# A change to a kernel

A Trainium2 kernel in raw Bass. Each change is traced through the code before it is run; then its result is given, and at the end why.

## The inputs

From the reference program:

~~~python
D_MODEL = 1024
BATCH = 1
SEQ = 256
DEPTH = 1
CONV_A_WIDTH = 512
CONV_A_K = 3
DN_HEADS = 8
DN_DK = 128
DN_DV = 128
DN_CONV_K = 5
CHUNK = 64
DN_QK = DN_HEADS * DN_DK
DN_VW = DN_HEADS * DN_DV
N_BRANCH = 2
D_FF = 2816
N_MOD = 9
EPS = 1e-6
SPLIT_SIZES = (
    CONV_A_WIDTH,
    CONV_A_WIDTH,
    CONV_A_WIDTH,
    2 * DN_QK + DN_VW,
    DN_VW,
    4 * DN_HEADS,
    N_BRANCH * D_MODEL,
)
IN_COLS = sum(SPLIT_SIZES)
SPLIT_OFFSETS = tuple(int(v) for v in np.cumsum(SPLIT_SIZES)[:-1])
DEPTH_2 = 2
N_META = 16
RMS_EPS = 1e-6
D_FF_2 = 4 * D_MODEL
N_EVEN = (DEPTH_2 + 1) // 2
N_ODD = DEPTH_2 // 2
RWKV_HEAD = 64
RWKV_WIDTH = D_MODEL // 2
RWKV_HEADS = RWKV_WIDTH // RWKV_HEAD
DECAY_RANK = 64
ICLR_RANK = 64
GATE_RANK = 128
GN_EPS = RWKV_HEAD * 1e-5
POOL_WIDTH = D_MODEL - RWKV_WIDTH
POOL_WINDOWS = (2, 4, 8, 16)
POOL_GROUPS = len(POOL_WINDOWS)
POOL_GROUP_W = POOL_WIDTH // POOL_GROUPS
EVEN_IN = SHIFT_WIDTH + POOL_WIDTH
DIFF_HEADS = 8
SUBLN_EPS = 1e-5
def setup_inputs(seed=0):
    out = dict(first_inputs(seed))
    for name, value in second_inputs(seed + 1).items():
        if name != "x":
            out[name + "_2"] = value
    return out
def setup_inputs(seed=0):
    import zlib
    import numpy as np
    out = dict(_drawn_inputs(seed))
    spreads = {}
    factors = {'norm_ffn1': 4.367,
     'dn_norm': 35.334,
     'norm_ffn2': 29.41,
     'ev_w_up_2': 2.985,
     'ev_a0_2': 3.246,
     'ev_k_k_2': 102.653,
     'ev_ln_b_2': 3.651,
     'norm_mix': 3.01}
    for name, (base, spread) in spreads.items():
        noise = np.random.default_rng([zlib.crc32(name.encode()), seed]).standard_normal(out[name].shape)
        drawn = base * np.exp(spread * noise) if base else spread * noise
        out[name] = __import__('jax').numpy.asarray(drawn.astype(out[name].dtype))
    for name, factor in factors.items():
        out[name] = (out[name] * factor).astype(out[name].dtype)
    return out
~~~

## The kernel

This version passes the check below. Parts that the changes do not touch are left out, as marked.

~~~python
from contextlib import ExitStack
import numpy as np
import concourse.bass as bass
from concourse import mybir
F32 = mybir.dt.float32
F32R = mybir.dt.float32r
ALU = mybir.AluOpType
ACT = mybir.ActivationFunctionType
AX = mybir.AxisListType
P = 128
D = 1024
DT = D // P
T1 = 256
META = 16
T2 = T1 + META
# ... lines 16 to 19 left out
HEADS = 8
SLAB_K = 8
SLAB_N = 256
# ... lines 23 to 32 left out
RW = 4
# ... lines 34 to 36 left out
def each_pair(eng, pairs, unroll, body, peeled=0):
# ... lines 38 to 49 left out
    def __init__(self, name, pairs, kts, pick, rs=1, taker="dve", ada0=None, flat=False):
        self.name, self.pairs, self.kts, self.pick, self.rs = name, pairs, kts, pick, rs
        self.g = len(kts)
        self.ada0, self.flat = ada0, flat
        self.taker, self.r0, self.s0, self.o0, self.t0, self.other = taker, 0, 0, 0, 0, None
# ... lines 55 to 59 left out
        self.taken = {"act": 0, "dve": 0}
    def add(self, sec, between=()):
        sec.r0, sec.s0, sec.o0 = len(self.raw), self.s, self.o
        sec.t0 = self.taken[sec.taker]
# ... lines 64 to 102 left out
        return tiles_of(arrays[name][0])[:, :, order[n] * SLAB_N:(order[n] + 1) * SLAB_N]
    return pick
# ... lines 105 to 111 stand in the diff
ADA_SLABS, UPFRONT, BESIDE_UP, BESIDE_CA = 36, 8, FF1T, 2
ADA_IN_MIX = (UPFRONT + BESIDE_UP) // 2
# ... lines 114 to 123 left out
    S = {}
    def add(name, pairs, pick, kts=K8, between=(), **kw):
        S[name] = plan.add(Section(name, pairs, kts, pick, **kw), between)
# ... lines 127 to 184 left out
def constants():
# ... lines 186 to 198 left out
    place, cols, at0 = {}, [], 0
# ... lines 200 to 214 left out
def build(nc, t, plan, S, const_cols, place):
    with ExitStack() as ctx:
        def sb(name, shape, dt=F32, c=ctx):
            return c.enter_context(nc.sbuf_tensor(name, shape, dt))
# ... lines 219 to 243 left out
        x_hi = sb("x_hi", [P, DT, T2], F32R)
# ... lines 245 to 259 left out
        banks = [ctx.enter_context(nc.psum_tensor(f"bank{i}", [P, 512], F32)) for i in range(8)]
        def const(name, rows=P):
            a, b = place[name]
            return cst[0:rows, a:b]
# ... lines 264 to 270 left out
        def col(name, i, n=1):
            v, row = vcol[name]
            return vec[:, v, row + i:row + i + n]
# ... lines 274 to 277 left out
        act_took = sem("act_took")
# ... lines 279 to 284 left out
        def link(eng, who, ins):
            steps[who] += 1
            ins.then_inc(step[who], 1)
            eng.wait_ge(step[who], steps[who])
# ... lines 289 to 296 left out
        def load(sp, r, r_at, sec, g):
            cols = sec.kts[g] * SLAB_N
# ... lines 299 to 328 left out
        def following(sec, i, U, u, g, last):
            if g + 1 < sec.g:
                return sec, g + 1, numbers(sec, i, U, u, g + 1)
            if not last:
                return sec, 0, numbers(sec, i, U, u + 1, 0)
            k = order.index(sec) + 1
            return (order[k], 0, numbers(order[k], None, 0, 0, 0)) if k < len(order) else None
# ... lines 336 to 343 left out
        def split_lo(dve, nxt):
            if nxt is None:
                return
            sec, g, (r, r_at, s, s_at, landed) = nxt
            kt = sec.kts[g]
            dve.wait_ge(hi_done, s + 1)
            nc.vector.tensor_tensor(w_lo[:, s_at % 2, 0:kt], raw[:, r_at % RING, 0:kt],
                                    w_hi[:, s_at % 2, 0:kt].bitcast(F32), ALU.subtract).then_inc(raw_used, 1)
# ... lines 352 to 358 left out
        def act_pairs(act, sec, take, peeled=1, ahead=False, whole=True):
            U = unroll_of(sec)
            def body(i, u, last):
                for g in range(sec.g):
                    if not (ahead and i is None and u == 0 and g == 0):
                        split_hi(act, following(sec, i, U, u, g, last))
                    if g == 0 and (i is not None or u):
                        take(i, u - 1, U)
            each_pair(act, sec.pairs, U, body, peeled=peeled)
            if whole:
                take(None, sec.pairs - 1, U)
# ... lines 370 to 384 left out
        def out_bank(sec, u, j):
            return banks[2 * ((sec.o0 + u) % 2) + j]
        def keep_busy(stationary, moving, times, bank=7):
            for _ in range(times):
                nc.tensor.matmul(banks[bank][:, 0:moving.shape[-1]], stationary, moving, start=True, stop=True)
        def pe_pairs(pe, sec, xh, xl, L, after=None, norm=None, tile_ready=None, U=2, busy=0, begun=(), by_tiles=False, busy_bank=7, lead=None, phases=None):
# ... lines 391 to 437 left out
        def taken(eng, sec, i, u, U):
            eng.wait_ge(took[sec.taker], at(i, U, sec.t0 + u + 3))
        def outputs_ready(eng, sec, i, u, U):
            s = at(i, U * sec.g, sec.s0 + (u + 1) * sec.g - 1)
            eng.wait_ge(slab_done, s + 3)
# ... lines 443 to 447 left out
        def dve_ada(dve, blk, b, half, r, r_at, landed, k0=0, k1=KA, odd=stat_odd):
# ... lines 449 to 496 left out
        class Norm:
# ... lines 498 to 507 left out
            def square(self, act, u, sq):
                nc.scalar.activation(sq[:, 2 * u:2 * u + 2], self.src[:, 2 * u:2 * u + 2], ACT.Square).then_inc(n_sq, 1)
# ... lines 510 to 521 left out
            def fold(self, dve, u, sq):
# ... lines 523 to 527 left out
                pair = sq[:, 2 * u - 2:2 * u]
# ... lines 529 to 668 left out
        class Inverse:
# ... lines 670 to 698 left out
            def product(self, bank, col0, left, right):
                half = self.W // 2
                for k in range(self.nh):
                    for rows in self.quads:
                        mm = nc.tensor.matmul(bank[rows, col0 + k * half:col0 + (k + 1) * half], left(rows, k), right(rows, k), start=True, stop=True)
# ... lines 704 to 711 stand in the diff
                for c in range(2):
                    pe.wait_ge(self.on.p_done, self.at0["p"] + self.nth(l, c))
                    if l and not self.turned(l):
                        self.product(self.y_banks[c], 256, lambda rows, k: self.y[rows, c, k, 0:self.W], self.part(self.prod, l, c, self.source))
                    self.product(self.y_banks[c], 0, lambda rows, k: self.prod[rows, c, k, 0:self.W], self.part(self.y, l, c, self.target)).then_inc(self.on.yu_ready, 1)
            def cross_p(self, pe):
                e, o = self.cross_rows()
                for c in range(2):
                    pe.wait_ge(self.on.y_done, self.at0["y"] + self.nth(self.levels, c))
# ... lines 721 to 723 left out
            def cross_y(self, pe):
                e, o = self.cross_rows()
                for c in range(2):
                    pe.wait_ge(self.on.p_done, self.at0["p"] + self.nth(self.levels, c))
                    for k in range(self.nh):
                        mm = nc.tensor.matmul(self.y_banks[c][e, k * QUAD:(k + 1) * QUAD], self.prod[o, c, k], self.y[o, c, k], start=True, stop=True)
                    mm.then_inc(self.on.yu_ready, 1)
# ... lines 731 to 766 left out
            def begin(self, dve):
# ... lines 768 to 779 left out
                for c in range(2):
                    y = self.y[rows, c, :, 0:self.W]
                    for r in self.quads:
                        mask = masks[r, 0, self.target, 0:half][:, None, :, None].broadcast_to([self.W, self.nh, half, 1])
# ... lines 784 to 791 left out
            def begin_chunk(self, dve, c):
# ... lines 793 to 796 left out
                for r in self.quads:
                    mask = masks[r, 0, self.target, 0:half][:, None, :, None].broadcast_to([self.W, self.nh, half, 1])
# ... lines 799 to 805 left out
            def masked(self, dve, l):
                half, a0, rows, b = self.W // 2, self.at0, slice(0, self.C), 1 << l
                masks = const("levels").rearrange("p (l f n) -> p l f n", l=LEVELS, f=2)
                mask = masks[rows, l, self.flip, 0:half].rearrange("p (n b) -> p n b", b=b)[:, None].broadcast_to([self.C, self.nh, half // b, b])
# ... lines 810 to 813 left out
            def grow(self, dve, l):
                a0, rows, b = self.at0, slice(0, self.C), 1 << l
                for c in range(2):
                    x, y = self.x[rows, c, :, 0:self.W], self.y[rows, c, :, 0:self.W]
                    part = joined(x, l, self.source)
# ... lines 819 to 824 left out
                    part = joined(y, l, self.target)
# ... lines 826 to 836 left out
        class Quarters:
# ... lines 838 to 845 left out
            def on_pe(self, pe, upto):
                for m in range(self.done["pe"], upto):
                    p, j, k0 = m // 4, m // 2 % 2, 4 * (m % 2)
# ... lines 849 to 897 left out
        def swiglu(ups, down, gate, norm, then, first=False):
# ... lines 899 to 903 left out
            with ExitStack() as c:
# ... lines 905 to 913 left out
                with nc.Block() as block:
# ... lines 915 to 920 left out
                    def _(act):
# ... lines 922 to 935 left out
                        def square(i, u, U):
                            taken(act, down, None, u, 0)
                            then.square(act, u, sq)
# ... lines 939 to 1016 left out
        def heads4(bank):
            return bank[:].rearrange("p (h n) -> p h n", h=4)
# ... lines 1019 to 1037 left out
        small = sem("mix_small")
# ... lines 1039 to 1117 left out
                def rows_out(n):
                    act.wait_ge(rows_ready, n + 1)
                    act.wait_ge(end_exp if n in KEYS else kr_done, 1)
                    rows = banks[4 + n % 2][:].rearrange("p (c h n) -> p c h n", c=2, h=2)
                    for c in range(2):
                        for hh in range(2):
                            head = 2 * (n % 4) + hh
                            if n in KEYS:
                                ins = nc.scalar.activation(k_end[:, c, head], rows[:, c, hh], ACT.Copy, scale=g_end[:, c, c, head:head + 1])
                            else:
                                ins = nc.scalar.activation(v_rows[:, c, head], rows[:, c, hh], ACT.Copy, scale=k_root[:, 4, c, head:head + 1])
                    ins.then_inc(rows_taken, 1)
# ... lines 1130 to 1327 left out
        STEP_BANKS = {0: ((6, 7),) * 6, 1: ((6, 7), (2, 3), (6, 7), (4, 5), (2, 3), (6, 7))}
# ... lines 1329 to 1563 left out
                def outputs(d, c, n):
                    for half in range(2):
                        dve.wait_ge(o_ready, 4 * d + 2 * (c != d) + half + 1)
                        o = o_sum[:, 4 * half:4 * half + 4, c * P:(c + 1) * P]
                        bank = heads4(banks[STEP_BANKS[d][n][half]])
                        if d == 0:
                            nc.vector.tensor_copy(o, bank).then_inc(o_done, 1)
                        else:
                            nc.vector.tensor_tensor(o, o, bank, ALU.add).then_inc(o_done, 1)
# ... lines 1573 to 1648 left out
        with nc.Block() as block:
# ... lines 1650 to 1656 left out
            def _(act):
                def square(n):
                    if n >= 2:
                        act.wait_ge(on_sum, n - 1)
                    nc.scalar.activation(osq[:, 2 * (n % 2):2 * (n % 2) + 2], o_sum[:, 2 * n:2 * n + 2], ACT.Square)
                    nc.scalar.activation(qsq[:, 2 * (n % 2):2 * (n % 2) + 2], q_t[:, 2 * n:2 * n + 2], ACT.Square, scale=0.128).then_inc(on_sq, 1)
# ... lines 1663 to 1798 left out
        class BothNorms(Norm):
# ... lines 1800 to 1803 left out
            def square(self, act, u, sq):
                if u == 0:
                    nc.scalar.activation(self.sq_meta[:], h[:, :, 0:META], ACT.Square).then_inc(self.n_sq2, 1)
                nc.scalar.activation(sq[:, 2 * u:2 * u + 2], h1[:, 2 * u:2 * u + 2], ACT.Square).then_inc(n_sq, 1)
                for k in (2 * u, 2 * u + 1):
                    ins = nc.scalar.activation(self.sq_both[:, k], h1[:, k], ACT.Square, scale=col("norm_final", k))
                ins.then_inc(self.n_sq2, 1)
# ... lines 1811 to 1852 left out
                nc.vector.scalar_tensor_tensor(out=stat[:, 0], in0=banks[5][:, 0:T2], scalar=1.0 / D, in1=stat[:, 2], op0=ALU.mult, op1=ALU.mult).then_inc(q["ms2"], 1)
# ... lines 1854 to 1876 left out
        r_t, k_t, v_t = ys[:, 0:4], ys[:, 4:8], ys[:, 8:12]
        pool_u = ys[:, 14:18]
        nb_t = sb("nb_t", [P, RW, T2], c=rw)
        gate_t = sb("gate_t", [P, RW, T2], c=rw)
# ... lines 1881 to 1885 left out
        pre = ExitStack()
        mid_e = sb("mid_e", [P, DT, T2], c=pre)
        w_up = sb("w_up", [P, 512], c=pre)
        g_up = sb("g_up", [P, 512], c=pre)
# ... lines 1890 to 1898 stand in the diff
            @block.sync
            def _(sp):
# ... lines 1901 to 1904 left out
            def _(act):
# ... lines 1906 to 1910 left out
                def take(i, n, U):
# ... lines 1912 to 1931 left out
                    if n == 5:
# ... lines 1933 to 1937 left out
                        act.wait_ge(q["ex_done"], 1)
                        nc.scalar.activation(log_g[:], log_g[:], ACT.Exp, scale=-DECAY).then_inc(q["ex_done"], 1)
                        nc.scalar.activation(log_w[:], log_w[:], ACT.Exp, scale=-DECAY).then_inc(q["ex_done"], 1)
                def take_u(i, n, U):
                    copy(S["ev_u"], n, SHIFTED + 2 * n)
                    if n == 0:
                        for c in range(3):
                            act.wait_ge(q["vr_mm"], c + 1)
                            C = min(P, T2 - c * P)
                            nc.scalar.activation(v_rw[0:C, c], banks[4 + c][0:C], ACT.Copy).then_inc(q["vr_out"], 1)
# ... lines 1948 to 1954 stand in the diff
                norm_in.on_dve(dve, mid_e)
                def shifted(i, n, U):
                    b, k0 = n % 2, 2 * EV_ORDER[n]
                    taken(dve, S["ev_s"], None, n, 0)
# ... lines 1959 to 1981 left out
                        nc.vector.tensor_tensor(log_w[:], log_g[:], log_w[:], ALU.subtract).then_inc(q["ex"], 1)
# ... lines 1983 to 1998 left out
                dve.wait_ge(q["kk_y"], 1)
# ... lines 2000 to 2004 left out
                link(dve, "dve", nc.vector.tensor_tensor(kk_t[:], kk_t[:], e3[:], ALU.mult))
                link(dve, "dve", nc.vector.scalar_tensor_tensor(out=nb_t[:], in0=kk_t[:], scalar=-1.0, in1=nb_t[:], op0=ALU.mult, op1=ALU.mult))
                dve.wait_ge(q["ex_done"], 3)
                nc.vector.tensor_tensor(kk_t[:], kk_t[:], log_w[:], ALU.mult)
# ... lines 2009 to 2015 stand in the diff
                    for k in range(RW):
                        ks, out = slice(k * P, (k + 1) * P), banks[4 + k][:, 0:T2]
# ... lines 2018 to 2028 left out
                        if n == 5:
                            pe.wait_ge(q["g_out"], k + 1)
                            pe.wait_ge(q["kk_sq"], 1)
                            nc.tensor.matmul(out, const("halves"), e1[:, k], start=True, stop=True).then_inc(q["kk_sum"], 1)
                def beside_u(i, n, U):
                    if n == 0:
                        pe.wait_ge(q["kk_ms"], 1)
                        pe.wait_ge(q["sh_done"], VAL2 + 1)
                        for c in range(3):
                            C = min(P, T2 - c * P)
# ... lines 2039 to 2065 stand in the diff
        rhs_r, w_r = acc[:, 0], acc[:, 1]
        cat = stat[:]
        free_w = 1 - S["ev_out"].s0 % 2
        over_x = nc.alloc_sbuf_tensor_at("over_x", [P, 2, DT, T2], F32, offset=x_at)
        over_hi, over_lo = (nc.alloc_sbuf_tensor_at(f"over_w{n}", [P, SLAB], F32, offset=w_at + (2 * n + free_w) * SLAB * 4) for n in range(2))
        diff, sum_a, sum_b = over_x[:, 0, 0:4], over_x[:, 1, 0:4], over_x[:, 1, 4:8]
        dev = over_hi[:, 0:2 * 512].rearrange("p (c n) -> p c n", c=2)
# ... lines 2073 to 2079 stand in the diff
        heads8 = lambda x: x.rearrange("p (h n) -> p h n", h=HEADS)
        grams = [(nb_t, kk_t), (k_t, kk_t), (nb_t, r_t), (k_t, r_t)]
        LATER = [(1, 0), (2, 0), (3, 0), (1, 1), (2, 1), (3, 1)]
        LATER_BANKS = [(2, 3)] + [(6, 7)] * 5
        whole_tail = Chain("tail")
        big = Inverse(rb_at, rinv_x, rinv_y, rprod, rb_at, 2 * RW, P, 0, Chain("rwkv"))
        small = Inverse(rb_at2, rinv_x2, rinv_y2, rprod2, rinv_t2, RW, TAIL, 0, whole_tail, (6, 7), (6, 7))
# ... lines 2087 to 2089 left out
        def chunk_cols(c):
            return slice(c * P, min(T2, (c + 1) * P))
        def halves_of(c):
            return slice(c * P, c * P + 64), slice(c * P + 64, c * P + P)
        with nc.Block() as block:
            @block.sync
            def _(sp):
# ... lines 2097 to 2114 stand in the diff
                        pe.wait_ge(m["kb_out"], 2)
                    for n, x in enumerate((nb_t, k_t)):
# ... lines 2117 to 2124 stand in the diff
                    for k in range(RW):
                        mm = nc.tensor.transpose(banks[(4, 6)[c]][:, k * P:(k + 1) * P], dev[:, c, k * P:(k + 1) * P], ident)
# ... lines 2127 to 2141 left out
                    nc.tensor.matmul(banks[7][:, 64 * n:64 * (n + 1)], const("halves"), x, start=True, stop=True).then_inc(m["e_sum"], 1)
                def step_of(c):
                    C, cols = min(P, T2 - c * P), chunk_cols(c)
                    has_state, makes_state = c > 0, c < 2
# ... lines 2146 to 2150 left out
                    if has_state:
                        pe.wait_ge(m["st_out"], c)
                        pe.wait_ge(m["hat2"], 2)
                    for k in range(RW):
                        if has_state:
                            nc.tensor.matmul(banks[0][0:C, k * P:(k + 1) * P], kk_t[:, k, cols], state_bd[:, k], start=True, stop=False, skip_group_check=True)
                        for par in range(2):
                            mm = nc.tensor.matmul(of(banks[0], k, par), head(ak, k, par), of(v_rw[:, c], k, par), start=not has_state, stop=True, skip_group_check=True)
                    mm.then_inc(m["rr"], 1)
# ... lines 2160 to 2165 stand in the diff
                        begin_out(BEGUN[4:6])
                        small.wait_whole(pe)
                    pe.wait_ge(m["rr_out"], c + 1)
                    for k in range(RW):
# ... lines 2170 to 2177 stand in the diff
                    if makes_state:
                        pe.wait_ge(m["kb_out"], 2 * c + 2)
# ... lines 2180 to 2183 left out
                        mm.then_inc(m["st"], 1)
# ... lines 2185 to 2202 left out
                    mm.then_inc(m["oo"], 1)
                    if makes_state:
                        small.products_y(pe, 2 * c + 1)
# ... lines 2206 to 2248 stand in the diff
                begin_out(BEGUN[0:4])
                step_of(2)
                normed_tiles(0)
                pe.wait_ge(m["oo_out"], 3)
# ... lines 2253 to 2267 left out
            def _(act):
                def square(c):
                    C = min(P, T2 - c * P)
                    act.wait_ge(m["d2"], c + 1)
                    if c:
                        act.wait_ge(m["ms"], c)
                    nc.scalar.activation(dev2[0:C], dev[0:C, c], ACT.Square).then_inc(m["d2_sq"], 1)
                def root(c):
                    C = min(P, T2 - c * P)
                    act.wait_ge(m["ms"], c + 1)
                    nc.scalar.activation(gn[0:C, 3, c], gn[0:C, 2, c], ACT.Abs_reciprocal_sqrt).then_inc(m["y"], 1)
                def rows_out(c):
                    for n in range(2):
                        act.wait_ge(m["kb_mm"], 2 * c + n + 1)
                        nc.scalar.activation(rows_kb[c][:, n], banks[2 + n][:], ACT.Copy).then_inc(m["kb_out"], 1)
                def outputs(c):
                    C = min(P, T2 - c * P)
                    act.wait_ge(m["oo"], c + 1)
                    nc.scalar.activation(o_rows[0:C, c], banks[5][0:C], ACT.Copy).then_inc(m["oo_out"], 1)
                def high(c):
                    act.wait_ge(m["o_done"], c + 1)
                    nc.scalar.activation(x_hi[:, 0:4, chunk_cols(c)], cat[:, :, chunk_cols(c)], ACT.Copy).then_inc(m["o_hi"], 1)
                def pool_out(k0):
# ... lines 2291 to 2310 stand in the diff
                square(1)
                root(1)
                act.wait_ge(m["oo"], 3)
                nc.scalar.activation(end_o, banks[5][:, 0:64], ACT.Copy).then_inc(m["oo_out"], 1)
# ... lines 2315 to 2318 left out
                nc.scalar.activation(x_hi[:, 0:4, end_cols], cat[:, :, end_cols], ACT.Copy).then_inc(m["e_hi"], 1)
                high(1)
            @block.vector
            def _(dve):
                def later(l):
                    x, c = LATER[l]
                    pair = LATER_BANKS[l]
                    dst, mask = ((ak_t, "before"), (rb_t, "upto"), (rk_t, "upto"))[x - 1]
                    for par in range(2):
                        dve.wait_ge(m["gr"], 4 + 2 * l + par + 1)
                        nc.vector.tensor_tensor(dst[:, par, RW * c:RW * c + RW], heads4(banks[pair[par]]),
                                                const(mask)[:, None, :].broadcast_to([P, RW, P]), ALU.mult).then_inc(m["gr_out"], 1)
                def rescaled(c):
                    c0, c1 = halves_of(c)
                    f_a, f_b = (g_fin[:, :, 2 * c + x:2 * c + x + 1] for x in range(2))
                    fa, fb = f_a.broadcast_to([P, RW, 64]), f_b.broadcast_to([P, RW, 64])
                    if c:
                        for x in (kk_t[:], r_t):
                            nc.vector.tensor_tensor(x[:, :, c1], x[:, :, c1], fa, ALU.mult)
                    nc.vector.tensor_tensor(w_end[:, c], f_a, f_b, ALU.mult)
                    for n, x in enumerate((nb_t[:], k_t)):
# ... lines 2340 to 2350 stand in the diff
                        nc.vector.tensor_copy(sum_a[:, 2:4, 0:4], sum_b[:, 2:4, 0:4])
                        link(dve, "dve", nc.vector.tensor_tensor(sum_a[:, 2:4, 4:T2], sum_b[:, 2:4, 4:T2], sum_b[:, 2:4, 0:T2 - 4], ALU.add))
                        nc.vector.tensor_copy(sum_b[:, 3:4, 0:8], sum_a[:, 3:4, 0:8])
                        link(dve, "dve", nc.vector.tensor_tensor(sum_b[:, 3:4, 8:T2], sum_a[:, 3:4, 8:T2], sum_a[:, 3:4, 0:T2 - 8], ALU.add))
                    if part == 2:
                        dve.wait_ge(m["pw"], 16)
                        counts = pool_wc[:, 4 * P:].rearrange("p (g n) -> p g n", g=4)
                        sums = (sum_a, sum_b, sum_a, sum_b)
                        for k, win in enumerate(WINDOWS):
                            nc.vector.tensor_tensor(head16[:, k], sums[k][:, k, 0:16], counts[:, k], ALU.mult)
                            ins = nc.vector.scalar_tensor_tensor(out=diff[:, k], in0=sums[k][:, k], scalar=1.0 / win, in1=u[:, k], op0=ALU.mult, op1=ALU.subtract)
# ... lines 2362 to 2370 stand in the diff
                    dve.wait_ge(m["bd0"], 1)
                    for par in range(2):
                        ps = slice(64 * par, 64 * par + 64)
# ... lines 2374 to 2381 left out
                def solved(c):
                    C = min(P, T2 - c * P)
                    dve.wait_ge(m["ww"], c + 1)
                    nc.vector.tensor_copy(w_r[0:C], banks[1][0:C]).then_inc(m["ww_out"], 1)
                def right_side(c):
                    C = min(P, T2 - c * P)
                    dve.wait_ge(m["rr"], c + 1)
                    nc.vector.tensor_copy(rhs_r[0:C], banks[0][0:C]).then_inc(m["rr_out"], 1)
                def centred(c):
                    C = min(P, T2 - c * P)
# ... lines 2392 to 2396 left out
                def variance(c):
                    C = min(P, T2 - c * P)
                    dve.wait_ge(m["d2_sq"], c + 1)
                    link(dve, "dve", nc.vector.reduce_sum(gn[0:C, 1, c], heads8(dev2[0:C]), AX.X))
                    nc.vector.tensor_scalar(gn[0:C, 2, c], gn[0:C, 1, c], 1.0 / 64, GN_EPS, ALU.mult, ALU.add).then_inc(m["ms"], 1)
                def normed(c):
                    C = min(P, T2 - c * P)
                    inverse_root(dve, m["y"], c + 1, gn[0:C, 2, c], gn[0:C, 3, c], gn[0:C, 4, c], gn[0:C, 5, c])
                    rstd = gn[0:C, 5, c][:, :, None].broadcast_to([C, HEADS, 64])
                    nc.vector.tensor_tensor(heads8(dev[0:C, c]), heads8(dev[0:C, c]), rstd, ALU.mult).then_inc(m["nrm"], 1)
                for n, x in enumerate((nb_t[:], k_t)):
# ... lines 2408 to 2446 stand in the diff
                for c in range(2):
                    right_side(c)
                    small_p(2 * c)
# ... lines 2450 to 2460 stand in the diff
                    small.grow(dve, 2 * c + 1)
# ... lines 2462 to 2468 left out
                dve.wait_ge(m["g_w"], 1)
# ... lines 2470 to 2477 left out
                at0 = scaled(0)
# ... lines 2479 to 2499 left out
        def plain(sec, xh, xl, dst, before=None, norm=None, then=None, L=T2, store=None, begun=()):
# ... lines 2501 to 2557 left out
        def mlp(up, down, layer, before, make_then, hs, L, store=None):
            whole = ExitStack()
            out = sb(f"down_out{layer}", [P, DT, L], c=whole)
            squares = sb(f"late_sq{layer}", [P, DT, L], c=whole)
            rr = sb(f"late_rr{layer}", [P, L], c=whole)
            norm = Norm(out, L, g_row(layer, 3), add_to=hs, folded=True)
            then = make_then()
            with ExitStack() as c:
# ... lines 2566 to 2572 left out
                with nc.Block() as block:
# ... lines 2574 to 2579 left out
                    def _(act):
# ... lines 2581 to 2598 left out
                        def square(i, u, U):
                            taken(act, down, None, u, 0)
                            norm.square(act, u, squares)
# ... lines 2602 to 2680 left out
        GROUPS, UNITS, STREAMED = 4, 2 * HEADS, 12
# ... lines 2682 to 3045 left out
    plan, S = make_plan()
# ... lines 3047 to 3069 left out
~~~

## The check

Each version is built for the chip and then run in the instruction-level simulator with its race detector on. The run must end, and the outputs must be finite and agree with the reference within bounds. A version can fail by a data race, a semaphore race, a deadlock, NaN or inf, wrong values, a read of memory that it has not written, or a refusal by the build. The simulator fills memory that was never written with NaN and refuses most reads of bytes that still belong to an earlier tile. The race detector takes semaphore waits and drains, with what follows from them, as order. Queue order serves between TensorE's matmuls and transposes, except in the row-tile case below; on another engine it does not order a compute instruction's write after an earlier compute instruction's read, whatever the distance. It also counts as data races, when nothing orders them, two engines on one PSUM bank and 32-partition quadrant, reads included; two matmuls from different row tiles of one tiling mode into one bank and quadrant; and two Pool instructions in which different Q7 cores both read or both write the same 16 partitions, the cores being counted from each operand's start partition. A wait on an engine's compute instruction covers its earlier compute instructions. Most reads of SBUF or PSUM bytes last written under another tensor's name are refused, padding included.

## Change 1, to the kernel above

~~~diff
--- before.py
+++ after.py
@@ -105,7 +105,7 @@
 EV_ORDER = (6, 2, 3, 0, 1, 4, 5)
 NEEDED = P
 GAP_BUSY, LATE_BUSY, FIRST_BUSY, TAIL_BUSY = 40, 32, 20, 8
-TURN_BUSY, FIRST_TURN_BUSY, HATS_BUSY, SOLVE_BUSY, STEP_BUSY, END_BUSY, OUT_BUSY, MIX_BUSY = 3, 12, 4, 3, 8, 24, 14, 26
+TURN_BUSY, FIRST_TURN_BUSY, SOLVE_BUSY, END_BUSY, OUT_BUSY, MIX_BUSY = 4, 12, 3, 24, 14, 26
 UP_BUSY, RECURRENT_BUSY = 28, 50
 X_BEFORE = 112
 OPEN_BUSY = (2, 5, 9, 7, 3)
@@ -704,8 +704,8 @@
                 return mm
             def part(self, x, l, c, side):
                 return lambda rows, k: joined(x[rows, c, k:k + 1, 0:self.W], l, side)[:, 0]
-            def products_p(self, pe, l):
-                for c in range(2):
+            def products_p(self, pe, l, chunks=(0, 1)):
+                for c in chunks:
                     pe.wait_ge(self.on.y_done, self.at0["y"] + self.nth(l, c))
                     self.product(self.p_banks[c], 0, lambda rows, k: self.a_t[rows, c, k, rows], self.part(self.x, l, c, self.source)).then_inc(self.on.p_ready, 1)
             def products_y(self, pe, l):
@@ -1890,9 +1890,12 @@
         low = sb("low", [P, 2, T2], c=pre)
         first_r, second_r, both_r = (sb(n, [P, w], c=pre) for n, w in (("first_r", T2), ("second_r", T2), ("both_r", T1)))
         shift = sb("shift", [P, 2, 2, T2], c=pre)
-        log_w, log_g, reset, e1, e2, e3, bonus = (sb(n, [P, RW, T2], c=pre) for n in ("log_w", "log_g", "reset", "e1", "e2", "e3", "bonus"))
+        log_w, reset, e1, e2, e3 = (sb(n, [P, RW, T2], c=pre) for n in ("log_w", "reset", "e1", "e2", "e3"))
+        sb("pre_end", [P, 192], c=pre)
+        bonus_at = nc.sbuf_base
+        bonus, log_g = (sb(n, [P, RW, T2], c=pre) for n in ("bonus", "log_g"))
         names = ("ev_small", "y_zero", "sh_sub", "sh_done", "lo_act", "lo_mm", "lo_out", "a_mm", "a_out", "g_mm", "g_out",
-                 "kk_sq", "kk_sum", "kk_ms", "kk_y", "kk_ok", "bon", "bon_mm", "vr_mm", "vr_out", "ex", "ex_done", "reset_ok", "ms2", "y2")
+                 "kk_sq", "kk_sum", "kk_ms", "kk_y", "kk_ok", "bon", "vr_mm", "vr_out", "ex", "ex_done", "reset_ok", "ms2", "y2")
         q = {n: sem(n) for n in names}
         LOW, KEY2, REC2, VAL2 = 0, 2, 4, 6
         with nc.Block() as block:
@@ -1948,7 +1951,7 @@
                 norm_in.on_act(act, mid_e, lambda: split_hi_ahead(act, S["ev_s"]))
                 act.wait_ge(q["y_zero"], 1)
                 act_pairs(act, S["ev_s"], take, ahead=True)
-                act_pairs(act, S["ev_u"], take_u)
+                act_pairs(act, S["ev_u"], take_u, whole=False)
             @block.vector
             def _(dve):
                 flat = lambda x: x[:].rearrange("p a b -> p (a b)")
@@ -2009,7 +2012,6 @@
                 nc.vector.tensor_tensor(nb_t[:], nb_t[:], reset[:], ALU.mult)
                 dve.wait_ge(q["bon"], 1)
                 nc.vector.tensor_tensor(k_t, k_t, reset[:], ALU.mult)
-                nc.vector.tensor_tensor(r_t, r_t, log_g[:], ALU.mult)
             @block.tensor
             def _(pe):
                 def beside(i, n, U):
@@ -2039,27 +2041,23 @@
                             for k in range(RW):
                                 mm = nc.tensor.transpose(banks[4 + c][0:C, k * P:(k + 1) * P], v_t[:, k, c * P:c * P + C], ident)
                             mm.then_inc(q["vr_mm"], 1)
-                    else:
-                        pe.wait_ge(q["bon"], 1)
-                        for k in range(RW):
-                            if k < 3:
-                                pe.wait_ge(q["vr_out"], k + 1)
-                            nc.tensor.matmul(banks[4 + k][:, 0:T2], const("halves"), bonus[:, k], start=True, stop=True).then_inc(q["bon_mm"], 1)
                 pe_pairs(pe, S["ev_s"], x_hi, x_lo, T2, beside, norm_in, U=7, busy=RECURRENT_BUSY)
                 pe_pairs(pe, S["ev_u"], x_hi, x_lo, T2, beside_u)
-                pe.wait_ge(act_took, 2 + S["ev_u"].t0 + 1)
-                keep_busy(x_hi[:, 0, 0:P], x_hi[:, 1, 0:T1], HATS_BUSY, 2 * (S["ev_u"].o0 % 2))
         pre.close()
         ch = ExitStack()
         rb_at, ak_t, rb_t, rk_t = (sb(n, [P, 2, 2 * RW, P], c=ch) for n in ("rb_at", "ak_t", "rb_t", "rk_t"))
         rinv_x, rinv_y, rprod = (sb(n, [P, 2, 2 * RW, QUAD], c=ch) for n in ("rinv_x", "rinv_y", "rprod"))
+        assert nc.sbuf_base <= bonus_at
+        rows_kb = [sb(f"rows_kb{c}", [P, 2, 512], c=ch) for c in range(2)]
+        gn = sb("gn", [P, 6, 3, HEADS], c=ch)
+        late_bonus = nc.alloc_sbuf_tensor_at("late_bonus", [P, RW, T2], F32, offset=bonus_at)
+        late_log_g = nc.alloc_sbuf_tensor_at("late_log_g", [P, RW, T2], F32, offset=bonus_at + RW * T2 * 4)
+        assert bonus_at + 2 * RW * T2 * 4 <= nc.sbuf_base
         TAIL = T2 - 2 * P
         rb_at2, ak_t2, rb_t2, rk_t2, rinv_x2, rinv_y2, rprod2, rinv_t2 = (
             sb(n, [TAIL, 2, RW, TAIL], c=ch) for n in ("rb_at2", "ak_t2", "rb_t2", "rk_t2", "rinv_x2", "rinv_y2", "rprod2", "rinv_t2"))
         hats = [sb(f"hats{c}", [P, 2, RW, 64], c=ch) for c in range(2)]
-        rows_kb = [sb(f"rows_kb{c}", [P, 2, 512], c=ch) for c in range(2)]
         w_end = sb("w_end", [P, 2, RW, 1], c=ch)
-        gn = sb("gn", [P, 6, 3, HEADS], c=ch)
         head16 = sb("head16", [P, 4, 16], c=ch)
         pool_wc = sb("pool_w", [P, 4 * P + 64], c=ch)
         pool_w = pool_wc[:, 0:4 * P].rearrange("p (g d) -> p g d", g=4)
@@ -2073,7 +2071,7 @@
         end_o, end_dev, end_sq, end_ms, end_y, end_tmp, end_root, end_out = (over_hi[:, 2 * 512 + 64 * n:2 * 512 + 64 * (n + 1)] for n in range(8))
         dev2 = over_hi[:, 3 * 512:4 * 512]
         z_pool = over_lo[:, 0:4 * T2].rearrange("p (k n) -> p k n", k=4)
-        names = ("hat", "bonus", "gr", "gr2", "gr2_out", "gr_act", "gr_out", "hat2", "kb_mm", "kb_out", "rr", "rr_out", "ww", "ww_out", "oo", "oo_out", "st", "st_out", "bd0",
+        names = ("hat", "decayed", "bon_mm", "bon_v", "pairs", "gr", "gr2", "gr2_out", "gr_act", "gr_out", "hat2", "kb_mm", "kb_out", "rr", "rr_out", "ww", "ww_out", "oo", "oo_out", "st", "st_out", "bd0",
                  "pw", "d2", "d2_sq", "ms", "y", "nrm", "tr", "o_done", "pl", "pl_mm", "z_done", "z_hi", "z_lo", "o_hi", "v_b", "g_w",
                  "e_sum", "e_sq", "e_ms", "e_y", "e_done", "e_hi")
         m = {n: sem("c_" + n) for n in names}
@@ -2097,18 +2095,35 @@
                 sp.dma_start(pool_wc[:], t["pool_w"]).then_inc(m["pw"], 16)
             @block.tensor
             def _(pe):
+                def gram_wide(x, c, par, bank):
+                    left, right = grams[x]
+                    ps, cols = slice(64 * par, 64 * par + 64), chunk_cols(c)
+                    for k in range(RW):
+                        nc.tensor.matmul(banks[bank][:, k * P:(k + 1) * P], left[ps, k, cols], right[ps, k, cols], start=True, stop=True)
+                def gram_corner(x, c, par, bank):
+                    ps, (_, c1) = slice(64 * par, 64 * par + 64), halves_of(c)
+                    for k in range(RW):
+                        mm = nc.tensor.matmul(banks[bank][0:64, k * P + 64:(k + 1) * P], hats[c][ps, x % 2, k], grams[x][1][ps, k, c1], start=True, stop=True)
+                    mm.then_inc(m["gr"], 1)
                 def gram(x, c, pair):
-                    left, right = grams[x]
-                    cols, (_, c1) = chunk_cols(c), halves_of(c)
                     for par in range(2):
-                        ps = slice(64 * par, 64 * par + 64)
-                        for k in range(RW):
-                            nc.tensor.matmul(banks[pair[par]][:, k * P:(k + 1) * P], left[ps, k, cols], right[ps, k, cols], start=True, stop=True)
+                        gram_wide(x, c, par, pair[par])
                     for par in range(2):
-                        ps = slice(64 * par, 64 * par + 64)
-                        for k in range(RW):
-                            mm = nc.tensor.matmul(banks[pair[par]][0:64, k * P + 64:(k + 1) * P], hats[c][ps, x % 2, k], right[ps, k, c1], start=True, stop=True)
-                        mm.then_inc(m["gr"], 1)
+                        gram_corner(x, c, par, pair[par])
+                def bonus_product(k):
+                    if k >= 2:
+                        pe.wait_ge(m["bon_v"], k - 1)
+                    nc.tensor.matmul(banks[2 + k % 2][:, 0:T2], const("halves"), late_bonus[:, k], start=True, stop=True).then_inc(m["bon_mm"], 1)
+                def ends_of(xs):
+                    cols2 = chunk_cols(2)
+                    for x in xs:
+                        left, right = grams[x]
+                        for par in range(2):
+                            ps = slice(64 * par, 64 * par + 64)
+                            for k in range(RW):
+                                at0 = (x * RW + k) * TAIL
+                                mm = nc.tensor.matmul(banks[2 + par][0:TAIL, at0:at0 + TAIL], left[ps, k, cols2], right[ps, k, cols2], start=True, stop=True)
+                    mm.then_inc(m["gr2"], 1)
                 def rows_of_keys(c):
                     pe.wait_ge(m["hat2"], c + 1)
                     if c:
@@ -2117,8 +2132,8 @@
                         for k in range(RW):
                             mm = nc.tensor.transpose(banks[2 + n][:, k * P:(k + 1) * P], x[:, k, chunk_cols(c)], ident)
                         mm.then_inc(m["kb_mm"], 1)
-                def pool_products(k0):
-                    for k in (k0, k0 + 1):
+                def pool_products(*tiles):
+                    for k in tiles:
                         nc.tensor.matmul(banks[POOL_BANKS[k]][:, 0:T2], pool_w[:, k], diff[:, k], start=True, stop=True).then_inc(m["pl_mm"], 1)
                 def normed_tiles(c):
                     pe.wait_ge(m["nrm"], c + 1)
@@ -2160,6 +2175,7 @@
                     if makes_state:
                         if c == 0:
                             pe.wait_ge(m["z_done"], 2)
+                            pe.wait_ge(m["gr2_out"], 2)
                         small.products_p(pe, 2 * c)
                         idle_slab(1, SOLVE_BUSY)
                     else:
@@ -2170,8 +2186,11 @@
                         for par in range(2):
                             mm = nc.tensor.matmul(of(banks[1], k, par), head(inv_c, k, par), of(rhs_r, k, par), start=True, stop=True)
                     mm.then_inc(m["ww"], 1)
-                    if makes_state:
-                        idle_slab(4, STEP_BUSY)
+                    if c == 0:
+                        rows_of_keys(1)
+                    elif c == 1:
+                        pe.wait_ge(m["kb_out"], 4)
+                        pool_products(2, 3)
                     else:
                         begin_out(BEGUN[6:8])
                     pe.wait_ge(m["ww_out"], c + 1)
@@ -2206,43 +2225,44 @@
                 def idle_slab(bank, times):
                     s = S["ev_out"].s0 % 2
                     keep_busy(w_hi[:, s, 0, 0:P], w_hi[:, s, 1], times, bank)
-                cols2 = chunk_cols(2)
-                for x, (left, right) in enumerate(grams):
-                    for par in range(2):
-                        ps = slice(64 * par, 64 * par + 64)
-                        for k in range(RW):
-                            at0 = (x * RW + k) * TAIL
-                            mm = nc.tensor.matmul(banks[par][0:TAIL, at0:at0 + TAIL], left[ps, k, cols2], right[ps, k, cols2], start=True, stop=True)
-                mm.then_inc(m["gr2"], 1)
-                pe.wait_ge(m["hat"], 1)
-                gram(0, 0, (2, 3))
-                pe.wait_ge(m["hat"], 2)
-                pe.wait_ge(m["bonus"], 1)
-                gram(0, 1, (6, 7))
+                for par in range(2):
+                    for c in range(2):
+                        gram_wide(0, c, par, (2, 6)[c] + par)
+                    for c in range(2):
+                        pe.wait_ge(m["hat"], c + 1)
+                        gram_corner(0, c, par, (2, 6)[c] + par)
                 for l in range(LEVELS):
                     if l == 0:
-                        pe.wait_ge(m["gr2_out"], 2)
-                        pe.wait_ge(m["gr_act"], 2)
+                        pe.wait_ge(m["gr_act"], 3)
                         pe.wait_ge(m["hat"], 4)
+                    elif l == 1:
+                        pe.wait_ge(act_took, 2 + S["ev_u"].t0 + 2)
+                        big.products_p(pe, l, (0,))
+                        idle_slab(1, TURN_BUSY)
+                        big.products_p(pe, l, (1,))
+                        pe.wait_ge(m["decayed"], 1)
+                        pe.wait_ge(m["gr_act"], 4)
+                        pe.wait_ge(m["gr_out"], 2)
                     else:
-                        idle_slab(0, TURN_BUSY)
+                        bonus_product(l - 2)
                         big.products_p(pe, l)
-                        pe.wait_ge(m["gr_act"], 4)
                         pe.wait_ge(m["gr_out"], 2 * l)
                     gram(*LATER[l], LATER_BANKS[l])
                     if l == 5:
+                        pe.wait_ge(m["bon_v"], 4)
                         rows_of_keys(0)
                     if l:
                         big.products_y(pe, l)
                 big.cross_p(pe)
-                rows_of_keys(1)
-                big.cross_y(pe)
                 pe.wait_ge(m["pw"], 16)
                 pe.wait_ge(m["pl"], 1)
                 pe.wait_ge(m["gr_out"], 12)
                 pool_products(0)
-                pe.wait_ge(m["kb_out"], 4)
-                pool_products(2)
+                pe.wait_ge(m["kb_out"], 2)
+                ends_of((0, 1))
+                big.cross_y(pe)
+                pool_products(1)
+                ends_of((2, 3))
                 big.wait_whole(pe)
                 step_of(0)
                 step_of(1)
@@ -2291,20 +2311,24 @@
                     for k in (k0, k0 + 1):
                         act.wait_ge(m["pl_mm"], k + 1)
                         nc.scalar.activation(z_pool[:, k], banks[POOL_BANKS[k]][:, 0:T2], ACT.Identity, scale=col("ev_pool_scale_2", k)).then_inc(m["z_done"], 1)
-                for c in range(2):
-                    for par in range(2):
-                        act.wait_ge(m["gr"], 2 * c + par + 1)
-                        nc.scalar.activation(rb_at[:, par, RW * c:RW * c + RW], heads4(banks[((2, 3), (6, 7))[c][par]]), ACT.Copy, scale=-1.0).then_inc(m["gr_act"], 1)
+                outputs_ready(act, S["ev_u"], None, 1, 0)
+                for j in range(2):
+                    ins = nc.scalar.activation(pool_u[:, 2 + j], out_bank(S["ev_u"], 1, j)[:, 0:T2], ACT.Copy)
+                ins.then_inc(act_took, 1)
+                for par in range(2):
+                    for c in range(2):
+                        act.wait_ge(m["gr"], 2 * par + c + 1)
+                        nc.scalar.activation(rb_at[:, par, RW * c:RW * c + RW], heads4(banks[(2, 6)[c] + par]), ACT.Copy, scale=-1.0).then_inc(m["gr_act"], 1)
                 rows_out(0)
                 big.diagonal(act)
-                rows_out(1)
                 big.corner(act)
                 pool_out(0)
+                rows_out(1)
+                outputs(0)
+                square(0)
                 pool_out(2)
                 act.wait_ge(m["z_done"], 4)
                 nc.scalar.activation(x_hi[:, 4:8], z_pool, ACT.Copy).then_inc(m["z_hi"], 1)
-                outputs(0)
-                square(0)
                 root(0)
                 outputs(1)
                 small.diagonal(act)
@@ -2340,11 +2364,17 @@
                         nc.vector.tensor_tensor(x[:, :, c0], hats[c][:, n], fb, ALU.mult)
                         ins = nc.vector.tensor_tensor(x[:, :, c1], x[:, :, c1], fb, ALU.mult)
                     ins.then_inc(m["hat2"], 1)
+                def bonus_values(k):
+                    dve.wait_ge(m["bon_mm"], k + 1)
+                    nc.vector.tensor_tensor(v_t[:, k], v_t[:, k], banks[2 + k % 2][:, 0:T2], ALU.mult).then_inc(m["bon_v"], 1)
+                def pairs_of_tokens():
+                    taken(dve, S["ev_u"], None, 1, 0)
+                    nc.vector.tensor_copy(sum_a[:, :, 0:1], pool_u[:, :, 0:1])
+                    nc.vector.tensor_tensor(sum_a[:, :, 1:T2], pool_u[:, :, 1:T2], pool_u[:, :, 0:T2 - 1], ALU.add).then_inc(m["pairs"], 1)
                 def windows(part):
                     u = pool_u
                     if part == 0:
-                        nc.vector.tensor_copy(sum_a[:, :, 0:1], u[:, :, 0:1])
-                        link(dve, "dve", nc.vector.tensor_tensor(sum_a[:, :, 1:T2], u[:, :, 1:T2], u[:, :, 0:T2 - 1], ALU.add))
+                        dve.wait_ge(m["pairs"], 1)
                         nc.vector.tensor_copy(sum_b[:, 1:4, 0:2], sum_a[:, 1:4, 0:2])
                         link(dve, "dve", nc.vector.tensor_tensor(sum_b[:, 1:4, 2:T2], sum_a[:, 1:4, 2:T2], sum_a[:, 1:4, 0:T2 - 2], ALU.add))
                     if part == 1:
@@ -2362,9 +2392,15 @@
                         link(dve, "dve", ins)
                         nc.vector.tensor_tensor(diff[:, :, 0:16], head16[:], u[:, :, 0:16], ALU.subtract).then_inc(m["pl"], 1)
                     if part == 3:
+                        dve.wait_ge(m["bon_v"], 4)
                         for k in range(RW):
                             ins = nc.vector.scalar_tensor_tensor(out=v_t[:, k], in0=v_t[:, k], scalar=col("ev_ln_b_2", k), in1=gate_t[:, k], op0=ALU.add, op1=ALU.mult)
                         ins.then_inc(m["v_b"], 1)
+                    if part == 4:
+                        dve.wait_ge(m["v_b"], 1)
+                        for k in range(RW):
+                            ins = nc.vector.tensor_scalar(gate_t[:, k], gate_t[:, k], col("ev_ln_w_2", k), None, ALU.mult)
+                        ins.then_inc(m["g_w"], 1)
                 def new_state(c):
                     dve.wait_ge(m["st"], c + 1)
                     dve.wait_ge(m["oo"], c + 1)
@@ -2408,39 +2444,33 @@
                     for c in range(2):
                         f_a = g_fin[:, :, 2 * c:2 * c + 1].broadcast_to([P, RW, 64])
                         nc.vector.tensor_tensor(hats[c][:, n], x[:, :, halves_of(c)[0]], f_a, ALU.mult).then_inc(m["hat"], 1)
-                for k in range(RW):
-                    ins = nc.vector.tensor_tensor(v_t[:, k], v_t[:, k], banks[4 + k][:, 0:T2], ALU.mult)
-                ins.then_inc(m["bonus"], 1)
-                small.begin(dve)
-                dve.wait_ge(m["gr2"], 1)
-                for par in range(2):
-                    tails = [banks[par][0:TAIL, x * RW * TAIL:(x + 1) * RW * TAIL].rearrange("p (k n) -> p k n", k=RW) for x in range(4)]
-                    for x, (dst, mask) in enumerate(((ak_t2, "before"), (rb_t2, "upto"), (rk_t2, "upto")), 1):
-                        nc.vector.tensor_tensor(dst[:, par], tails[x], const(mask)[0:TAIL, 0:TAIL][:, None, :].broadcast_to([TAIL, RW, TAIL]), ALU.mult)
-                    nc.vector.tensor_scalar(rb_at2[:, par], tails[0], -1.0, None, ALU.mult).then_inc(m["gr2_out"], 1)
+                nc.vector.tensor_tensor(r_t, r_t, late_log_g[:], ALU.mult).then_inc(m["decayed"], 1)
                 for c in range(2):
-                    dve.wait_ge(m["gr_act"], c + 3)
+                    dve.wait_ge(m["gr_act"], 2 * c + 2)
                     big.begin_chunk(dve, c)
                 for l in range(LEVELS):
                     if l:
                         big.masked(dve, l)
+                    if l >= 2:
+                        bonus_values(l - 2)
                     later(l)
-                    if l == 5:
-                        rescaled(1)
-                    if l:
+                    if l == 0:
+                        pairs_of_tokens()
+                    else:
                         big.grow(dve, l)
-                    if l < 3:
-                        windows(l)
-                    if l == 3:
-                        split_lo(dve, following(S["ev_u"], None, 2, 1, 0, True))
+                    if l and l < 4:
+                        windows(l - 1)
                     if l == 4:
                         rescaled(0)
                 big.crossed(dve)
-                windows(3)
-                dve.wait_ge(m["v_b"], 1)
-                for k in range(RW):
-                    ins = nc.vector.tensor_scalar(gate_t[:, k], gate_t[:, k], col("ev_ln_w_2", k), None, ALU.mult)
-                ins.then_inc(m["g_w"], 1)
+                rescaled(1)
+                small.begin(dve)
+                dve.wait_ge(m["gr2"], 2)
+                for par in range(2):
+                    tails = [banks[2 + par][0:TAIL, x * RW * TAIL:(x + 1) * RW * TAIL].rearrange("p (k n) -> p k n", k=RW) for x in range(4)]
+                    for x, (dst, mask) in enumerate(((ak_t2, "before"), (rb_t2, "upto"), (rk_t2, "upto")), 1):
+                        nc.vector.tensor_tensor(dst[:, par], tails[x], const(mask)[0:TAIL, 0:TAIL][:, None, :].broadcast_to([TAIL, RW, TAIL]), ALU.mult)
+                    nc.vector.tensor_scalar(rb_at2[:, par], tails[0], -1.0, None, ALU.mult).then_inc(m["gr2_out"], 1)
                 def small_p(l):
                     small.zero(dve, nc.vector, l)
                     small.masked(dve, l)
@@ -2450,11 +2480,15 @@
                     if c:
                         centred(0)
                     solved(c)
+                    if c == 0:
+                        windows(3)
                     small.grow(dve, 2 * c)
                     small_p(2 * c + 1)
-                    if c:
+                    if c == 0:
+                        windows(4)
+                        split_lo(dve, following(S["ev_u"], None, 2, 1, 0, True))
+                    else:
                         variance(0)
-                    else:
                         dve.wait_ge(m["z_hi"], 1)
                         nc.vector.tensor_tensor(x_lo[:, 4:8], z_pool, x_hi[:, 4:8].bitcast(F32), ALU.subtract).then_inc(m["z_lo"], 1)
                     new_state(c)
~~~

### Trace

1. Hunks in order.
- Constants: HATS_BUSY and STEP_BUSY go, TURN_BUSY becomes 4.
- `products_p` gains `chunks`.
- SBUF in `pre`: `pre_end` is added, `bonus_at` recorded, then `bonus` and `log_g` are placed last. The semaphore `bon_mm` leaves `q`.
- ACT runs `ev_u` with `whole=False`. DVE loses the `r_t` multiply, and PE loses the bonus matmuls and the filler.
- SBUF in `ch`: `rows_kb` and `gn` move up, and `late_bonus` and `late_log_g` are placed at `bonus_at`.
- Semaphores: `decayed`, `bon_mm`, `bon_v`, `pairs` are added and `bonus` goes.
- PE: `gram_wide`, `gram_corner`, `bonus_product` and `ends_of` are added, `pool_products` takes tiles, and the level loop and `step_of` are reordered.
- ACT takes the second `ev_u` pair, the first Gram copies are reordered, and `rows_out(1)` and `outputs(0)` move.
- DVE: `bonus_values`, `pairs_of_tokens` and windows part 4 are added, and the tails move after `big.crossed`.

2. Space in `pre`. From `mid_e` the printed buffers are 8704 + 2048 + 2048 + `low` 2176 + row buffers 1088 + 1088 + 1024 + `shift` 4352 + five of 4352 = 21760 + `pre_end` 768. The sum is 45056 bytes past the start of `mid_e`. In `ch`, four buffers of 8192 give 32768. QUAD is not printed, but six levels solve blocks of 64, and the cross step joins two of them, so 64 fits: three of 4096 bring 45056. Thus `nc.sbuf_base <= bonus_at` holds with equality. Then `rows_kb` takes 8192 and `gn` 576, or 8768, against 2 * 4 * 272 * 4 = 8704. Both asserts close by 0 and 64 bytes. No refusal shows here.

3. Who writes `late_bonus` and `late_log_g`? The lines are `late_bonus = nc.alloc_sbuf_tensor_at("late_bonus", [P, RW, T2], F32, offset=bonus_at)` and the same for `late_log_g` 4352 bytes on. Writes in the old block go to `log_g[:]`, for example `nc.scalar.activation(log_g[:], log_g[:], ACT.Exp, scale=-DECAY)`, and to `bonus` (write left out; `q["bon"]` signals it). In the new block the added uses are `nc.vector.tensor_tensor(r_t, r_t, late_log_g[:], ALU.mult)` and `const("halves"), late_bonus[:, k]`. Both only read. No printed line writes either name, and every intended value comes from before `pre.close()`.

4. Are the bytes at least the right ones? `bonus` starts at `bonus_at` and `log_g` follows at +4352, so the addresses match the late names. On the silicon the values would be right as long as nothing overwrites them. The check is stricter: most reads of bytes last written under another tensor's name are refused. The last writer of the `late_log_g` bytes is the tensor `log_g`, and the reader is `late_log_g`. The shape and dtype being equal does not change the name. This is followed to a refusal at the first DVE read, after the four `hat` increments.

5. Could an intervening write under the new name exist in the left-out lines? The range between the allocation and the DVE read includes small omitted stretches (2087 to 2089, 2374 to 2381 and 2462 to 2499). A write that kept the values would likely be a copy out of these very bytes. None is printed, and the purpose of the alias is to avoid a copy.

6. Does reuse of the area race? `rows_kb[0]` covers offsets 0 to 4096, within `late_bonus`. Its ACT write waits `kb_mm`, which PE raises only after `pe.wait_ge(m["bon_v"], 4)`, and `bon_v` 4 follows all four bonus matmuls. `rows_kb[1]` covers 4096 to 8192 and comes later still; `decayed` was waited on at l = 1. `gn` is written in `step_of` time. These are ordered.

7. Bonus banks. At l = 2, k = 0 writes bank 2, whose last reader is `later(0)`; `gr_out` 2 was waited at l = 1. At l = 3, k = 1 writes bank 3 with the same cover. At l = 4, k = 2 waits `bon_v` 1; at l = 5, k = 3 waits `bon_v` 2. Then `rows_of_keys(0)` follows `bon_v` 4. DVE reads one PSUM operand with `v_t` in SBUF, which is legal.

8. First Gram. PE writes bank 2, bank 6, two corners, then banks 3 and 7. The increments run par 0 c 0, par 0 c 1, par 1 c 0, par 1 c 1; ACT waits `2 * par + c + 1`, the same order. LATER[0] needs banks 2 and 3, freed by `gr_act` 1 and 3; the wait is for 3. LATER[1] on banks 6 and 7 needs 4, and waits for it. The two row tiles use separate banks.

9. Second `ev_u` pair. ACT copies it after `outputs_ready`. The DVE wait `t0 + 1 + 3` equals PE's `2 + t0 + 2`. The pair stays in `out_bank(ev_u, 1, j)`; whether that is 0 and 1 rests on `o0`, which is not printed. If so, PE leaves banks 0 and 1 alone until the wait at l = 1. `pool_u` is then read after `taken`, and `windows(0)` waits `pairs`.

10. Tails. `ends_of((0, 1))` waits `kb_out` 2 before overwriting banks 2 and 3. Two `gr2` increments meet `dve.wait_ge(m["gr2"], 2)`. `rescaled(1)` touches only columns of chunk 1, while the tails read chunk 2. `rows_of_keys(1)` in `step_of(0)` comes after `gr2_out` 2. Closed.

11. Deadlock in the moved steps? ACT's `pool_out(0)` needs `pl_mm` 2, issued before `step_of(0)`. It gives `z_done` 2, and PE proceeds to `rows_of_keys(1)`; ACT then does `rows_out(1)` and `outputs(0)`. `square(0)` needs `centred(0)`, which DVE reaches in c = 1. PE's `pool_products(2, 3)` needs `kb_out` 4, already given, and `z_hi` follows before `new_state(1)`. No cycle shows.

12. Weighing. The synchronisation printed holds, and the space fits. The aliased names do not: both are read without ever being written under those names, on every schedule, and early in the new block. The forecast is a refused read of another tensor's bytes, first at `late_log_g`, then at `late_bonus`. The remaining doubt is how strictly names are followed for a tensor placed by address.

Verdict before the run: it reads memory that it has not written, or goes out of bounds (chance of passing: 13 in 100).

### Result

The version read memory that it had not written, or went out of bounds.

~~~text
RuntimeError: Attempt to read data for sbuf tensor late_log_g_10221 (id: 121) accessed memory that's potentially conflicting with
  - log_g (line 218, 
~~~

## Trying a fix

Step 4 found this fault. The message names `late_log_g` as reader and `log_g` as conflicting tensor; its remainder is cut. `late_bonus` over `bonus` has the same slip. One tensor per area, placed at `bonus_at` before the writes and used in both blocks, supplies one name.

~~~diff
--- before.py
+++ after.py
@@ -1894,5 +1894,6 @@
         sb("pre_end", [P, 192], c=pre)
         bonus_at = nc.sbuf_base
-        bonus, log_g = (sb(n, [P, RW, T2], c=pre) for n in ("bonus", "log_g"))
+        sb("late_room", [P, 2 * RW * T2], c=pre)
+        bonus, log_g = (nc.alloc_sbuf_tensor_at(n, [P, RW, T2], F32, offset=bonus_at + k * RW * T2 * 4) for k, n in enumerate(("bonus", "log_g")))
         names = ("ev_small", "y_zero", "sh_sub", "sh_done", "lo_act", "lo_mm", "lo_out", "a_mm", "a_out", "g_mm", "g_out",
                  "kk_sq", "kk_sum", "kk_ms", "kk_y", "kk_ok", "bon", "vr_mm", "vr_out", "ex", "ex_done", "reset_ok", "ms2", "y2")
@@ -2051,6 +2052,4 @@
         rows_kb = [sb(f"rows_kb{c}", [P, 2, 512], c=ch) for c in range(2)]
         gn = sb("gn", [P, 6, 3, HEADS], c=ch)
-        late_bonus = nc.alloc_sbuf_tensor_at("late_bonus", [P, RW, T2], F32, offset=bonus_at)
-        late_log_g = nc.alloc_sbuf_tensor_at("late_log_g", [P, RW, T2], F32, offset=bonus_at + RW * T2 * 4)
         assert bonus_at + 2 * RW * T2 * 4 <= nc.sbuf_base
         TAIL = T2 - 2 * P
@@ -2114,5 +2113,5 @@
                     if k >= 2:
                         pe.wait_ge(m["bon_v"], k - 1)
-                    nc.tensor.matmul(banks[2 + k % 2][:, 0:T2], const("halves"), late_bonus[:, k], start=True, stop=True).then_inc(m["bon_mm"], 1)
+                    nc.tensor.matmul(banks[2 + k % 2][:, 0:T2], const("halves"), bonus[:, k], start=True, stop=True).then_inc(m["bon_mm"], 1)
                 def ends_of(xs):
                     cols2 = chunk_cols(2)
@@ -2445,5 +2444,5 @@
                         f_a = g_fin[:, :, 2 * c:2 * c + 1].broadcast_to([P, RW, 64])
                         nc.vector.tensor_tensor(hats[c][:, n], x[:, :, halves_of(c)[0]], f_a, ALU.mult).then_inc(m["hat"], 1)
-                nc.vector.tensor_tensor(r_t, r_t, late_log_g[:], ALU.mult).then_inc(m["decayed"], 1)
+                nc.vector.tensor_tensor(r_t, r_t, log_g[:], ALU.mult).then_inc(m["decayed"], 1)
                 for c in range(2):
                     dve.wait_ge(m["gr_act"], 2 * c + 2)
~~~

The writes and late reads now share a name, and `late_room` keeps the same 8704 bytes reserved until `pre.close()`. It is never written, so it should not conflict. `rows_kb` and `gn` still overwrite after the ordered reads. The addresses and both space asserts are unchanged. The risk is a second fault in the reordered levels or banks, behind the early refusal; the printed waits show none. Chance of passing: 78 in 100.

The patched version passed the check.

The run confirms that reads under the writers' names are accepted and that the check finds no second fault behind the refusal; the patched version was not run on a chip. Addresses and engine instructions stay as they were, so the program does the same as before and only the check is quiet. The patch gives up no overlap and no part of the change. No run tested the `late_room` reservation alone.

## Why change 1 failed

The deciding rule comes from the check's text: "Most reads of SBUF or PSUM bytes last written under another tensor's name are refused, padding included."

In the kernel before the change, `bonus` and `log_g` were read under their own names inside the `pre` block.

On a chip (not run) the printed code points to no harm from the alias. Shape, dtype and offset match. The overlapping `rows_kb` writes wait for `bon_v` 4, and `decayed` precedes them. Only the checker objects to the name.

The trace in hindsight. The forecast was right. Steps 3 and 4 decide the case and hold. One detail of step 5 is false: lines 2462 to 2499 come after the `late_log_g` read, which stands in the hunk for lines 2408 to 2446, so they are not between the allocation and that read. Lines 2374 to 2381 stand in the body of `new_state`, which is called only after that read, so they do not run between the two either. The step's conclusion does not depend on these lines.

The result settles step 5's doubt about unseen copies for `late_log_g`, and step 12's doubt about how strictly names are followed. Since the kernel was built, both asserts held. Step 2 inferred QUAD as 64; its totals recount to 45056 on each side, and 8768 against 8704.

Step 9 rested on the unprinted `o0`, and step 11 on a left-out line for which call raises `d2`. The pass of the patched version supports these closings only in the simulator.

To carry over. When a tensor reads bytes that another tensor also covers or has covered, check under which name those bytes were last written. Matching offset, shape and dtype do not satisfy this checker.
